# A change to a kernel

A Trainium2 kernel in raw Bass. Each change is traced through the code before it is run; then its result is given, and at the end why.

## The inputs

From the reference program:

~~~python
D_MODEL = 2048
BATCH = 1
SEQ = 256
DEPTH = 1
CHUNK = 64
N_BRANCH = 4
BRANCH_WIDTH = D_MODEL // 2
POOL_WIDTH = BRANCH_WIDTH
POOL_WINDOWS = (2, 4, 8, 16)
POOL_GROUP = POOL_WIDTH // len(POOL_WINDOWS)
SSD_INNER = BRANCH_WIDTH
SSD_HEADDIM = 64
SSD_HEADS = SSD_INNER // SSD_HEADDIM
SSD_STATE = 128
SSD_GROUPS = 4
SSD_HPG = SSD_HEADS // SSD_GROUPS
SSD_CONV = 4
SSD_CONV_DIM = SSD_INNER + 2 * SSD_GROUPS * SSD_STATE
SSD_NORM_GROUPS = SSD_GROUPS
HGRN_KDIM = 128
HGRN_HEADS = BRANCH_WIDTH // HGRN_KDIM
HGRN_VDIM = BRANCH_WIDTH // HGRN_HEADS
HGRN_KEY_WIDTH = HGRN_HEADS * HGRN_KDIM
HGRN_VAL_WIDTH = HGRN_HEADS * HGRN_VDIM
MEM_TOKENS = 256
MEM_HEADS = 4
MEM_WIDTH = BRANCH_WIDTH
MEM_HEAD_DIM = MEM_WIDTH // MEM_HEADS
IN_SPLITS = (POOL_WIDTH, SSD_INNER, SSD_CONV_DIM, SSD_HEADS,
             HGRN_KEY_WIDTH, HGRN_KEY_WIDTH, HGRN_VAL_WIDTH, HGRN_VAL_WIDTH,
             MEM_WIDTH, N_BRANCH * D_MODEL)
IN_COLS = sum(IN_SPLITS)
N_EXPERTS = 64
~~~

The reference program's inputs, by name, type and shape:

~~~text
x: float32 [1, 256, 2048]
mem: float32 [1, 256, 2048]
w_in: float32 [1, 2048, 17424]
conv_w: float32 [1, 4, 2048]
conv_b: float32 [1, 2048]
dt_bias: float32 [1, 16]
a_log: float32 [1, 16]
d_skip: float32 [1, 16]
ssd_norm: float32 [1, 1024]
pool_w: float32 [1, 4, 256, 256]
pool_scale: float32 [1, 1024]
hgrn_lb: float32 [1, 1024]
hgrn_norm: float32 [1, 128]
w_mem_kv: float32 [1, 2048, 2048]
w_branch: float32 [1, 4, 1024, 2048]
w_o: float32 [1, 2048, 2048]
ln1_g: float32 [1, 2048]
ln1_b: float32 [1, 2048]
w_router: float32 [1, 2048, 64]
router_bias: float32 [1, 64]
w_exp_gate: float32 [1, 64, 2048, 256]
w_exp_up: float32 [1, 64, 2048, 256]
w_exp_down: float32 [1, 64, 256, 2048]
w_sh_gate: float32 [1, 2048, 256]
w_sh_up: float32 [1, 2048, 256]
w_sh_down: float32 [1, 256, 2048]
ln2_g: float32 [1, 2048]
ln2_b: float32 [1, 2048]
~~~

## The kernel

This version passes the check below. Parts that the changes do not touch are left out, as marked.

~~~python
import concourse.bass as bass
from concourse import mybir
from concourse.alu_op_type import AluOpType as ALU
f32 = mybir.dt.float32
f32r = mybir.dt.float32r
i32 = mybir.dt.int32
u8 = mybir.dt.uint8
ACT = mybir.ActivationFunctionType
AX = mybir.AxisListType
P = 128
D = 2048
S = 256
TT = S // P
KT = D // P
PARTS = 4
UK, UC = 8, 256
# ... lines 17 to 19 left out
DBLK = D // UC
UM = 12
WC = 512
WK = 4
WBLK = D // WC
UW = 24
OUT_ORDER = ((0, 0), (0, 1), (0, 2), (1, 0), (1, 1), (1, 2), (0, 3), (1, 3),
             (2, 0), (2, 1), (2, 2), (2, 3), (3, 0), (3, 1), (3, 2), (3, 3))
N_X = 4
N_KV = 16
N_P0 = N_X + N_KV
N_M0 = N_P0 + PARTS * UP
N_O0 = N_M0 + DBLK * UM
# ... lines 33 to 38 stand in the diff
TOPK, GROUPS, TOPG = 8, 8, 4
PAIRS = E // 2
CAP = 64
ROUTED_SCALE = 2.5
MASK_SCORE = -1e4
FE = 256
# ... lines 45 to 50 left out
def build_trunk(nc, units, params, hnorm, wdt, dtb, alog, poolm, poolw, xtok, lnp, wrt, rbias, wgu, wd, out):
    base = 16512
    def at(name, kb, shape, dt=f32):
        return nc.alloc_sbuf_tensor_at(name, shape, dt, offset=base + int(kb * 1024))
    xhi = at("xhi", 0, [P, KT, S], f32r)
    xlo = at("xlo", 16, [P, KT, S], f32r)
    raw = [at(f"raw{s}", 32 + 8 * s, [P, UK * UC]) for s in range(RAW)]
    whi = [at(f"whi{s}", 56 + 8 * s, [P, UK * UC], f32r) for s in range(SPLIT)]
    wlo = [at(f"wlo{s}", 72 + 8 * s, [P, UK * UC], f32r) for s in range(SPLIT)]
    ident = at("ident", 88, [P, P])
    later = at("later", 88.5, [P, P])
    upto = at("upto", 89, [P, P])
    before = at("before", 89.5, [P, P])
    ones = at("ones", 90, [P, P])
# ... lines 65 to 104 left out
    up = tmp("up", [P, 4, 3 + S])
# ... lines 106 to 124 left out
    ghi = at("merged_hi", 112, [P, KT, S], f32r)
    glo = at("merged_lo", 128, [P, KT, S], f32r)
    sig = at("sig", 192, [P, 2, TT, WC])
    macc = at("macc", 200, [P, TT, WC])
    mtmp = at("mtmp", 204, [P, WC])
    htok = at("h", 144, [P, TT, D])
    lng = [at("ln1_gain", 96, [P, D]), at("ln2_gain", 0, [P, D])]
    lnb = [at("ln1_bias", 104, [P, D]), at("ln2_bias", 8, [P, D])]
    bns = at("bns", 204, [P, TT, 4, 6])
# ... lines 134 to 162 stand in the diff
    wgt = at("wgt", 206.25, [P, TT, EP])
    slots = at("slots", 94.75, [P, CAP])
# ... lines 165 to 171 stand in the diff
    pick = at("pick", 200, [P, TT, 4, CAP], f32r)
    pickw = at("pickw", 202, [P, TT, 2, CAP])
    pickT = at("pickT", 203, [P, TT, P], f32r)
    eth = at("eth", 90.5, [P, FE])
    eact = at("eact", 91.5, [P, FE])
    eactT = at("eactT", 92.5, [P, 2, P])
    pickwT = at("pickwT", 93.5, [P, TT * P])
    wslot = at("wslot", 207.5, [P, 1])
    bank = [nc.alloc_psum_tensor(f"bank{b}", [P, 512], f32) for b in range(8)]
    def sem(name):
        return nc.alloc_semaphore(name)
    raw_full = [sem(f"raw_full{s}") for s in range(RAW)]
    hi_done, lo_done, unit_used = sem("hi_done"), sem("lo_done"), sem("unit_used")
    par_in, const_ok, dt_in = sem("par_in"), sem("const_ok"), sem("dt_in")
    mem_read = sem("mem_read")
    lb_e, lb_x = sem("lb_ready"), sem("lb_exp")
# ... lines 188 to 193 left out
    def dense(pe, n, u, out_bank, act_hi, act_lo, kofs, first, last, tokens_stationary):
        hi, lo = whi[u % SPLIT], wlo[u % SPLIT]
        pe.wait_ge(lo_done, n + 1)
        m = None
        for t in range(2):
            for k in range(UK):
                wh, wl = (w[:, k * UC:(k + 1) * UC] for w in (hi, lo))
                xh, xl = act_hi[:, kofs + k, :], act_lo[:, kofs + k, :]
                for j, (w, x) in enumerate(((wh, xh), (wh, xl), (wl, xh))):
                    if tokens_stationary:
                        lhsT, rhs = x[:, t * P:(t + 1) * P], w
                    else:
                        lhsT, rhs = w[:, t * P:(t + 1) * P], x
                    m = nc.tensor.matmul(out_bank[:, t * UC:(t + 1) * UC], lhsT, rhs,
                                         start=first and t == 0 and k == 0 and j == 0,
                                         stop=last and k == UK - 1 and j == 2, skip_group_check=True)
        m.then_inc(unit_used, 1)
        return m
    def dense_wide(pe, n, u, banks, act_hi, act_lo, kofs, first, last):
        hi, lo = whi[u % SPLIT], wlo[u % SPLIT]
        pe.wait_ge(lo_done, n + 1)
        m = None
        for t in range(TT):
            for k in range(WK):
                wh, wl = (w[:, k * WC:(k + 1) * WC] for w in (hi, lo))
                xh, xl = (x[:, kofs + k, t * P:(t + 1) * P] for x in (act_hi, act_lo))
                for j, (x, w) in enumerate(((xh, wh), (xh, wl), (xl, wh))):
                    m = nc.tensor.matmul(banks[t][:, :], x, w, start=first and k == 0 and j == 0,
                                         stop=last and k == WK - 1 and j == 2)
        m.then_inc(unit_used, 1)
        return m
    names = ("u_ok pmix_in pw_in dp_ps dp_ok yp_ps yp_ok qm_ok vm_ok sc_ps nmx_ok p_ok pn_ok pt_ps pt_ok cx_ps cx_ok "
             "f_exp kk_ok qt_ok lev_ps lev_ok lev_k x_ps x_ok vh_ok gt_ok gs_ok o_ps osq_ok oss_ps ovar_ok osd_ok yh_ok "
             "up_ok cv_ok tc_ok xc_ok xtp_ps xt_ok cb_ps cb_ok ta_ok dec_ps dec_ok g_ok y_ps tz_ok y1_ok ysq_ok "
             "yss_ps yvar_ok ysd_ok ys_ok vch").split()
    s = {n: sem("part_" + n) for n in names}
    dt_ps, dt_e, dt_l, dt_a, dt_w = sem("dt_ps"), sem("dt_e"), sem("dt_l"), sem("dt_a"), sem("dt_w")
    upz = sem("up_zeroed")
# ... lines 232 to 239 stand in the diff
         "gu_free wslot_ok y_split pick_ok pickw_ok ga_ps xg_act xg_dve gu_ps th_ok a_ok ch at_ps at_ok pt_ps pt_ok y_ps y_ok "
         "sc_ps acc_ok zero round_end out_ok g2 d_free".split()}
    gu_full = [sem(f"expert_gu_full{c}") for c in range(4)]
    d_full = [sem(f"expert_d_full{c}") for c in range(2)]
    VC = 35
    def unit_wait(i, per, b, u):
        assert per % RAW == 0
        return (i * (per // RAW) + (b + u) // RAW + 1) * 16
# ... lines 248 to 250 left out
    def _(sp):
        for u in range(RAW):
            sp.dma_start(raw[u][:, :], units[u]).then_inc(raw_full[u], 16)
        sp.dma_start(wdt_raw[:, :], wdt).then_inc(dt_in, 16)
        sp.dma_start(par[:, :, :], params).then_inc(par_in, 16)
        sp.dma_start(hnw[:, 0:1], hnorm).then_inc(par_in, 16)
        sp.dma_start(dtbias[:, :], dtb).then_inc(par_in, 16)
        sp.dma_start(aneg[:, :], alog).then_inc(par_in, 16)
        with sp.Fori(1, N_UNITS // RAW) as r:
            for u in range(RAW):
                sp.wait_ge(hi_done, r * RAW + (u + 1 - RAW))
                sp.wait_ge(lo_done, r * RAW + (u + 1 - RAW))
                sp.dma_start(raw[u][:, :], units[r * RAW + u]).then_inc(raw_full[u], 16)
        def load_down(pair, it):
# ... lines 265 to 279 stand in the diff
        with sp.If(n_rounds > 1):
            with sp.Fori(1, n_rounds) as b:
                with sp.Fori(0, PAIRS) as pair:
                    load_pair(b * PAIRS + pair, pair)
        sp.wait_ge(ex["gu_free"], n_rounds * (4 * PAIRS) + START)
        sp.dma_start(lng[1][:, :], lnp[2].partition_broadcast(P)).then_inc(ex["g2"], 16)
        sp.dma_start(lnb[1][:, :], lnp[3].partition_broadcast(P)).then_inc(ex["g2"], 16)
        for t in range(TT):
            for c in range(2):
                sp.wait_ge(og["scaled_ok"], 4 * TT + t * 4 + c * 2 + 2)
                sl = slice(c * 1024, (c + 1) * 1024)
                sp.dma_start(out[t * P:(t + 1) * P, sl], acc[t][:, sl]).then_inc(ex["out_ok"], 16)
        sp.wait_ge(ex["out_ok"], 32 * TT)
# ... lines 293 to 297 left out
    def _(pool):
# ... lines 299 to 326 left out
        with pool.Fori(0, PARTS) as p:
            pool.wait_ge(s["cx_ps"], p + START)
            pool.wait_ge(mem_read, NH)
            pool.wait_ge(unit_used, 2 * NH)
            nc.gpsimd.tensor_copy(vm[:, :, :], vmem[:, :, bass.ts(p, UC)]).then_inc(s["vm_ok"], 1)
        for i, n in enumerate((0, 2, 3)):
# ... lines 333 to 343 left out
            nc.gpsimd.tensor_tensor(ylo[n][:, :, :], yT[:, n, :, :], yhi[n][:, :, :].bitcast(f32), ALU.subtract)\
                .then_inc(mg["y_lo"], 1)
        pool.dma_start(rbias_t[:, :], rbias.partition_broadcast(P)).then_inc(og["w_in"], 16)
        pool.wait_ge(unit_used, N_M0 + (WBLK - 1) * UW + 12 - N_X)
        for t in range(TT):
            pool.dma_start(htok[:, t, :], xtok[t * P:(t + 1) * P, :]).then_inc(og["x_in"], 16)
        pool.wait_ge(mg["block_ok"], 2 * WBLK + START)
        pool.wait_ge(unit_used, N_O0 - N_X)
# ... lines 352 to 362 stand in the diff
            pe.wait_ge(dt_w, 2)
            pe.wait_ge(lo_done, len(FIRST))
            for t in range(TT):
                for k in range(KT):
                    sl = slice(t * P, (t + 1) * P)
                    nc.tensor.matmul(bank[7][:, 32 * t:32 * t + 32], xhi[:, k, sl],
                                     wdt_st[:, k, :, :].rearrange("p a h -> p (a h)"), start=k == 0, stop=False,
                                     skip_group_check=True)
# ... lines 371 to 386 left out
        def part(p, last_part):
# ... lines 388 to 416 left out
            def level(l):
# ... lines 418 to 421 left out
                for h in range(2):
                    if l < LEVELS - 1:
                        for t in range(TT):
                            sl = slice(t * P, (t + 1) * P)
# ... lines 426 to 561 left out
        def merge_turn(b):
            pe.wait_ge(mg["sum_ok"], b + 1)
            for i in range(2):
# ... lines 565 to 568 left out
                m.then_inc(mg["tr_ps"], 1)
# ... lines 570 to 574 left out
        for u, (c, kc) in enumerate(OUT_ORDER):
            banks = (bank[0:2], bank[2:4], bank[4:6], bank[0:2])[c]
            if u == 0:
                pe.wait_ge(mg["gate_ok"], 8 * WBLK + START)
            if u == 3:
                merge_turn(WBLK - 1)
                pe.wait_ge(mg["mul_ok"], 8 * WBLK + START)
# ... lines 582 to 619 stand in the diff
                    b = bank[2 + i % 5]
                    if i >= 5:
                        pe.wait_ge(sh["acc_ok"], i - 4)
                    for f in range(2):
                        sl = slice(f * 1024 + c * 512, f * 1024 + (c + 1) * 512)
                        for jj, (a, w) in enumerate(((shi, whi), (slo, whi), (shi, wlo))):
# ... lines 626 to 638 stand in the diff
        pe.wait_ge(sh["acc_ok"], 8)
        n_rounds = pe.value_load(rounds[0:1, 0:1], min_val=1, max_val=4)
        with pe.Fori(0, n_rounds) as b:
            pe.wait_ge(tk["lo_ok"], TT)
            def gather_block(i, j, before):
                pe.wait_ge(ex[("xg_act", "xg_dve")[j % 2]], b * (2 * PAIRS + 4) + before + START)
                for k in range(2):
                    o = bank[j % 2][:, k * Q4:(k + 1) * Q4]
                    sl = slice((2 * i + k) * P, (2 * i + k + 1) * P)
                    for t in range(TT):
                        for x, h in enumerate((tok_hi, tok_lo)):
                            mi = nc.tensor.matmul(o, h[:, t, sl], pick[:, t, :, :].rearrange("p j s -> p (j s)"),
                                                  start=t == 0 and x == 0, stop=t == TT - 1 and x == 1)
                mi.then_inc(ex["ga_ps"], 1)
            def scatter(i, chunks):
                for j in chunks:
                    t, c = j // 4, j % 4
                    pe.wait_ge(ex["acc_ok"], b * (8 * PAIRS + 8) + i * 8 + max(0, j - 1) + START)
                    for x, y in enumerate((yehi, yelo)):
                        mi = nc.tensor.matmul(bank[6 + c % 2][:, :], pickT[:, t, :], y[:, c * 512:(c + 1) * 512],
                                              start=x == 0, stop=x == 1)
                    mi.then_inc(ex["sc_ps"], 1)
# ... lines 661 to 663 left out
            with pe.Fori(0, PAIRS // 4) as four:
                for u in range(4):
# ... lines 666 to 672 left out
                    for c in range(4):
                        pe.wait_ge(gu_full[c], it * 16 + 16)
                        for k in range(4):
                            for j in range(2):
                                mi = nc.tensor.matmul(bank[3][CAP * j:CAP * j + CAP, :],
# ... lines 678 to 689 left out
                    for f in range(2):
                        mi = nc.tensor.transpose(bank[2][:, f * P:(f + 1) * P], eact[:, f * P:(f + 1) * P], ident[:, :])
# ... lines 692 to 696 left out
                    for t in range(TT):
                        mi = nc.tensor.transpose(bank[2][:, S + t * P:S + (t + 1) * P],
# ... lines 699 to 719 left out
    def _(act):
        for n, what in enumerate(FIRST):
# ... lines 722 to 730 left out
        def hi(n, u, count):
            act.wait_ge(raw_full[u % RAW], count)
            act.wait_ge(unit_used, n - N_X - SPLIT + 1)
            nc.scalar.activation(whi[u % SPLIT][:, :], raw[u % RAW][:, :], ACT.Copy).then_inc(hi_done, 1)
# ... lines 735 to 850 left out
        nc.scalar.activation(yhi[1][:, :, :], yT[:, 1, :, :], ACT.Copy).then_inc(mg["y1_hi"], 1)
        with act.Fori(0, WBLK) as b:
            for u in range(4, UW + 5):
                if u > 4:
                    hi(b * UW + (N_M0 + u), N_M0 + u, unit_wait(b, UW, N_M0, u))
                if u in (5, 11, 17, 23):
                    n = u // 6
                    act.wait_ge(unit_used, b * UW + (N_M0 + 6 * n + 4 - N_X))
# ... lines 859 to 862 left out
                if u == UW + 4:
                    act.wait_ge(mg["y_lo"], 3)
                    act.wait_ge(mg["y1_lo"], 1)
                    for i in range(2):
                        act.wait_ge(mg["tr_ps"], b * 2 + (i + 1))
                        nc.scalar.activation(ghi[:, bass.ds(b * 4 + 2 * i, 2), :],
# ... lines 869 to 912 stand in the diff
            def gathered(buf, i, before):
                act.wait_ge(ex["ga_ps"], b * (4 * PAIRS + 8) + before + 1 + START)
                nc.scalar.activation(xg[buf][:, 2 * i:2 * i + 2, :], bank[0][:, :].rearrange("p (k s) -> p k s", k=2),
                                     ACT.Copy).then_inc(ex["xg_act"], 1)
            for j in range(0, 8, 2):
                gathered(0, j, j)
            with act.Fori(0, PAIRS // 4) as four:
                for u in range(4):
# ... lines 921 to 924 left out
                    nc.scalar.activation(eth[:, :], bank[3][:, 0:FE], ACT.Tanh, scale=0.5).then_inc(ex["th_ok"], 1)
# ... lines 926 to 937 left out
                    for c in range(4):
                        act.wait_ge(ex["y_ps"], it * 4 + (c + 1) + START)
                        nc.scalar.activation(yehi[:, c * 512:(c + 1) * 512], bank[(4, 5, 0, 1)[c]][:, :], ACT.Copy,
                                             scale=wslot[:, :]).then_inc(ex["y_ok"], 1)
        norm_part(1)
    @block.vector
    def _(dve):
        V = nc.vector
        def lo(u, n, dst=None, src_hi=None):
            dve.wait_ge(hi_done, n + 1)
            V.tensor_tensor(wlo[u % SPLIT][:, :], raw[u % RAW][:, :], whi[u % SPLIT][:, :].bitcast(f32),
                            ALU.subtract).then_inc(lo_done, 1)
        for n, what in enumerate(FIRST):
# ... lines 951 to 954 left out
            else:
                h, l, j = what
                sl = slice(UK * j, UK * j + UK)
# ... lines 958 to 1192 left out
        with dve.Fori(0, WBLK) as b:
            c = [0]
            def mstep(ins):
                c[0] += 1
                ins.then_inc(mg["ch"], 1)
                dve.wait_ge(mg["ch"], b * 5 + c[0])
            for u in range(4, UW + 5):
                if u > 4:
                    lo(N_M0 + u, b * UW + (N_M0 + u))
                if u in (7, 13, 19, 25):
                    n = u // 6 - 1
                    dve.wait_ge(unit_used, b * UW + (N_M0 + 6 * n + 6 - N_X))
                    for t in range(TT):
                        dve.wait_ge(mg["gate_ok"], b * 8 + (2 * n + t + 1) + START)
                        dst = macc[:, t, :] if n == 0 else mtmp[:, :]
# ... lines 1208 to 1210 left out
                        if n > 0:
                            ins = V.tensor_tensor(macc[:, t, :], macc[:, t, :], mtmp[:, :], ALU.add)
                            if n == 3 and t == TT - 1:
                                ins.then_inc(mg["sum_ok"], 1)
                                dve.wait_ge(mg["sum_ok"], b + 1)
                            else:
                                mstep(ins)
                if u == UW + 4:
                    for i in range(2):
                        dve.wait_ge(mg["hi_ok"], b * 2 + (i + 1))
                        ks = bass.ds(b * 4 + 2 * i, 2)
                        V.scalar_tensor_tensor(glo[:, ks, :], bank[6 + i][:, :].rearrange("p (k t) -> p k t", k=2), 0.5,
                                               ghi[:, ks, :].bitcast(f32), ALU.mult, ALU.subtract)\
                            .then_inc(mg["block_ok"], 1)
            assert c[0] == 5
        def residual(c, units):
            dve.wait_ge(unit_used, N_O0 + units - N_X)
            for t in range(TT):
# ... lines 1229 to 1240 stand in the diff
            ins.then_inc(rt["ch"], 1)
            dve.wait_ge(rt["ch"], lch[0])
        def chunk_stats(src, c):
            for t in range(TT):
                lstep(V.bn_stats(bns[:, t, c, :], src[t][:, c * 512:(c + 1) * 512]))
        def norm_stats(k):
            for t in range(TT):
                lstep(V.bn_aggr(bna[:, t, :], bns[:, t, :, :]))
            V.tensor_scalar(bnr[:, :, 0:1], bna[:, :, 1:2], EPS, None, ALU.add).then_inc(og["stats_ok"], 1)
            dve.wait_ge(og["sd_ok"], k + 1)
            lstep(V.reciprocal(bnr[:, :, 2:3], bnr[:, :, 1:2]))
        def norm_scale(k, t, sl):
# ... lines 1253 to 1304 stand in the diff
        lstep(V.tensor_tensor(gcmp[:, :, :, :], ga, gb, ALU.is_equal))
        lstep(V.tensor_tensor(gcmp[:, :, :, :], gcmp[:, :, :, :],
                              glt[:, :, :].unsqueeze(1).broadcast_to([P, TT, GROUPS, GROUPS]), ALU.mult))
        lstep(V.tensor_tensor(gcmp2[:, :, :, :], ga, gb, ALU.is_gt))
        lstep(V.tensor_tensor(gcmp[:, :, :, :], gcmp[:, :, :, :], gcmp2[:, :, :, :], ALU.add))
        lstep(V.tensor_reduce(gpen[:, :, :], gcmp[:, :, :, :], AX.X, ALU.add))
        lstep(V.tensor_scalar(gmask[:, :, :], gpen[:, :, :], float(TOPG), None, ALU.is_lt))
# ... lines 1312 to 1316 left out
        for t in range(TT):
            lstep(V.max(top8[:, t, :], masked[:, t, :]))
            lstep(V.match_replace(repl[:, t, :], top8[:, t, :], masked[:, t, :], -3e38))
        V.tensor_tensor(sel[:, :, :], masked[:, :, :], repl[:, :, :], ALU.not_equal).then_inc(rt["sel_ok"], 1)
        def acc_start(chunks):
            for i in chunks:
                j, t, cc = i // 4, i // 2 % 2, i % 2
                dve.wait_ge(sh["dps"], i + 1)
# ... lines 1325 to 1350 stand in the diff
        n_rounds = dve.value_load(rounds[0:1, 0:1], min_val=1, max_val=4)
        with dve.Fori(0, n_rounds) as b:
            def choose(g):
                r = rank[:, :, bass.ds(g * 4, 4)].unsqueeze(3).broadcast_to([P, TT, 4, CAP])
                sl = slots[:, :].unsqueeze(1).unsqueeze(1).broadcast_to([P, TT, 4, CAP])
                V.tensor_tensor(pick[:, :, :, :], sl, r, ALU.is_equal).then_inc(ex["pick_ok"], 1)
            def weigh(g):
                r = rank[:, :, bass.ds(g * 2, 2)].unsqueeze(3).broadcast_to([P, TT, 2, CAP])
                w = wgt[:, :, bass.ds(g * 2, 2)].unsqueeze(3).broadcast_to([P, TT, 2, CAP])
                sl = slots[:, :].unsqueeze(1).unsqueeze(1).broadcast_to([P, TT, 2, CAP])
                V.tensor_tensor(pickw[:, :, :, :], sl, r, ALU.is_equal).then_inc(ex["round_end"], 1)
                dve.wait_ge(ex["round_end"], b * (PAIRS + 2) + (g + 1))
                V.tensor_tensor(pickw[:, :, :, :], pickw[:, :, :, :], w, ALU.mult).then_inc(ex["pickw_ok"], 1)
            def gathered(buf, i, before):
                dve.wait_ge(ex["ga_ps"], b * (4 * PAIRS + 8) + before + 1 + START)
                V.tensor_copy(xg[buf][:, 2 * i:2 * i + 2, :], bank[1][:, :].rearrange("p (k s) -> p k s", k=2))\
                    .then_inc(ex["xg_dve"], 1)
            def add_out(i, chunks):
                for j in chunks:
                    t, c = j // 4, j % 4
                    dve.wait_ge(ex["sc_ps"], b * (8 * PAIRS + 8) + (i * 8 + j + 1))
                    a = acc[t][:, c * 512:(c + 1) * 512]
# ... lines 1373 to 1386 stand in the diff
                    it = b * PAIRS + pair
                    buf, half = 1 - u // 2, u % 2
                    dve.wait_ge(ex["th_ok"], it + 1)
                    dve.wait_ge(ex["at_ps"], it + START)
                    V.scalar_tensor_tensor(eact[:, :], eth[:, :], 1.0, bank[3][:, 0:FE], ALU.add, ALU.mult)\
                        .then_inc(ex["ch"], 1)
                    dve.wait_ge(ex["ch"], it + 1)
                    V.scalar_tensor_tensor(eact[:, :], eact[:, :], 0.5, bank[3][:, FE:2 * FE], ALU.mult, ALU.mult)\
                        .then_inc(ex["a_ok"], 1)
# ... lines 1396 to 1404 left out
                    for c in range(4):
                        dve.wait_ge(ex["y_ok"], it * 4 + (c + 1) + START)
                        sl = slice(c * 512, (c + 1) * 512)
                        V.scalar_tensor_tensor(yelo[:, sl], bank[(4, 5, 0, 1)[c]][:, :], wslot[:, :],
                                               yehi[:, sl].bitcast(f32), ALU.mult, ALU.subtract).then_inc(ex["y_split"], 1)
# ... lines 1410 to 1416 left out
            V.tensor_scalar(rank[:, :, :], rank[:, :, :], float(CAP), None, ALU.subtract).then_inc(ex["round_end"], 1)
# ... lines 1418 to 1429 left out
def _wide(w):
    return w.reshape(WK, P, WC).transpose(1, 0, 2).reshape(P, WK * WC)
def _wide_columns(w):
    return [_wide(w[k:k + WK * P]) for k in range(0, w.shape[0], WK * P)]
def _columns(w):
    return [_unit(w[k:k + UK * P]) for k in range(0, w.shape[0], UK * P)]
def kernel(**inputs):
# ... lines 1437 to 1440 left out
    w_in, w_branch = v["w_in"][0], v["w_branch"][0]
# ... lines 1442 to 1446 left out
    units = []
# ... lines 1448 to 1450 left out
    for p in range(PARTS):
        for o in (o_mem, o_pool, o_f, o_q, o_xbc):
            units += _columns(w_in[:, o + p * UC:o + (p + 1) * UC])
        o_b, o_c = o_xbc + W + p * P, o_xbc + W + W // 2 + p * P
        units += _columns(np.concatenate([w_in[:, o_b:o_b + P], w_in[:, o_c:o_c + P]], axis=1))
        for o in (o_g, o_i, o_z):
            units += _columns(w_in[:, o + p * UC:o + (p + 1) * UC])
    for b in range(WBLK):
        sl = slice(b * WC, (b + 1) * WC)
# ... lines 1460 to 1467 stand in the diff
    params = np.zeros((P, PARTS, NP), np.float32)
    for p in range(PARTS):
        for t, c in enumerate((p * UC, p * UC + P, W + p * P, W + W // 2 + p * P)):
            params[:, p, 4 * t:4 * t + 4] = v["conv_w"][0][:, c:c + P].T
            params[:, p, 16 + t] = v["conv_b"][0][c:c + P]
        for j in range(2):
            c = p * UC + j * P
# ... lines 1475 to 1510 left out
~~~

## The check

Each version is built for the chip and then run in the instruction-level simulator with its race detector on. The run must end, and the outputs must be finite and agree with the reference within bounds. A version can fail by a data race, a semaphore race, a deadlock, NaN or inf, wrong values, a read of memory that it has not written, or a refusal by the build. The simulator fills memory that was never written with NaN and refuses most reads of bytes that still belong to an earlier tile.

## Change 1, to the kernel above

~~~diff
--- before.py
+++ after.py
@@ -33,6 +33,9 @@
 N_S0 = N_O0 + 2 * DBLK
 N_D0 = N_S0 + 4
 N_UNITS = N_D0 + 2
+LAST = (("o", 0), ("o", 1), ("o", 2), ("o", 3), ("o", 4), ("o", 5), ("s", 0), ("o", 6), ("o", 7), ("s", 1), ("o", 8),
+        ("o", 9), ("s", 2), ("o", 10), ("o", 11), ("s", 3), ("o", 12), ("o", 13), ("o", 14), ("o", 15), ("d", 0), ("d", 1))
+AT = {w: N_O0 + i for i, w in enumerate(LAST)}
 START = 1
 RAW, SPLIT = 3, 2
 E = 64
@@ -134,29 +137,29 @@
     bna = at("bna", 204.25, [P, TT, 2])
     bnr = at("bnr", 204.5, [P, TT, 4])
     wrt_raw = at("wrt_raw", 192, [P, KT, E])
-    wrt_st = at("wrt_stacked", 196, [P, KT, 2 * E], f32r)
     hhi = at("hhi", 112, [P, KT, S], f32r)
     hlo = at("hlo", 128, [P, KT, S], f32r)
-    stack_id = at("stack_id", 95.5, [P, E])
-    rsum = at("rsum", 104.5, [P, S])
-    sth = at("sth", 96, [P, 2 * S])
-    sact = at("sact", 98, [P, 2 * S])
-    shi = at("shi", 100, [P, 2, S], f32r)
-    slo = at("slo", 102, [P, 2, S], f32r)
+    hT = at("hT", 128, [P, KT, S])
+    s_hi = [at(f"s_hi{j}", (0, 16, 160, 176)[j], [P, UK * UC], f32r) for j in range(4)]
+    s_lo = [at(f"s_lo{j}", (8, 24, 168, 184)[j], [P, UK * UC], f32r) for j in range(4)]
+    sth = at("sth", 112, [P, 2 * S])
+    sact = at("sact", 114, [P, 2 * S])
+    shi = at("shi", 116, [P, 2, S], f32r)
+    slo = at("slo", 118, [P, 2, S], f32r)
     EE = [P, TT, E]
-    score, choice, masked, repl, sel, wsel, rtmp = (at(f"router{j}", 105.5 + j * 0.5, EE) for j in range(7))
-    gmax = at("gmax", 109, [P, TT, GROUPS, 8])
-    gsum = at("gsum", 109.5, [P, TT, GROUPS])
-    gcmp = at("gcmp", 109.75, [P, TT, GROUPS, GROUPS])
-    gcmp2 = at("gcmp2", 110.25, [P, TT, GROUPS, GROUPS])
-    gmask = at("gmask", 110.75, [P, TT, GROUPS])
-    gpen = at("gpen", 111, [P, TT, GROUPS])
-    top8 = at("top8", 111.25, [P, TT, 8])
-    wsum = at("wsum", 111.5, [P, TT, 2])
+    score, choice, masked, repl, sel, wsel, rtmp = (at(f"router{j}", 90.5 + j * 0.5, EE) for j in range(7))
+    gmax = at("gmax", 94, [P, TT, GROUPS, 8])
+    gsum = at("gsum", 200, [P, TT, GROUPS])
+    gcmp = at("gcmp", 200.25, [P, TT, GROUPS, GROUPS])
+    gcmp2 = at("gcmp2", 200.75, [P, TT, GROUPS, GROUPS])
+    gmask = at("gmask", 201.25, [P, TT, GROUPS])
+    gpen = at("gpen", 201.5, [P, TT, GROUPS])
+    top8 = at("top8", 201.75, [P, TT, 8])
+    wsum = at("wsum", 202, [P, TT, 2])
     rbias_t = at("router_bias", 95.25, [P, E])
     glt = at("group_before", 95, [P, GROUPS, GROUPS])
     acc = [at("acc0", 32, [P, D]), at("acc1", 192, [P, D])]
-    tok_hi = at("h_tok_hi", 128, [P, TT, D], f32r)
+    tok_hi = at("h_tok_hi", 96, [P, TT, D], f32r)
     tok_lo = at("h_tok_lo", 144, [P, TT, D], f32r)
     EP = E + 8
     rank = at("rank", 205.5, [P, TT, EP])
@@ -165,7 +168,7 @@
     rounds = at("rounds", 207.25, [P, 1], i32)
     rcnt = at("rcnt", 207.3125, [P, 4])
     wgu_t = [at(f"wgu{c}", (0, 16, 160, 176)[c], [P, 2, 4, 2 * FE]) for c in range(4)]
-    wd_t = [at("wd0", 112, [P, 2, D]), at("wd1", 96, [P, 2, D])]
+    wd_t = [at("wd0", 128, [P, 2, D]), at("wd1", 112, [P, 2, D])]
     xg = [at(f"xg{j}", 40 + 16 * j, [P, KT, Q4]) for j in range(2)]
     yehi = at("ye_hi", 72, [P, D], f32r)
     yelo = at("ye_lo", 80, [P, D], f32r)
@@ -232,8 +235,8 @@
     dt_chain = sem("dt_chain")
     mg = {n: sem("merge_" + n) for n in "y1_hi y1_lo y_hi y_lo gate_ok mul_ok block_ok ch sum_ok tr_ps hi_ok".split()}
     og = {n: sem("out_" + n) for n in
-         "x_in res_ok ln_in stats_ok sd_ok nrm_ok scaled_ok tr_ps hi_ok lo_ok ln_ch w_in whi_ok wlo_ok".split()}
-    rt = {n: sem("router_" + n) for n in "ps sum_ok lg_ps exp_ok sel_ok rk_ps ch rounds_ok ready".split()}
+         "x_in res_ok ln_in stats_ok sd_ok nrm_ok scaled_ok tr_ps ht_ok hi_ok lo_ok ln_ch w_in".split()}
+    rt = {n: sem("router_" + n) for n in "ps exp_ok sel_ok rk_ps ch rounds_ok ready".split()}
     tk = {n: sem("tokens_" + n) for n in "alpha_ok hi_ok lo_ok".split()}
     sh = {n: sem("shared_" + n) for n in "th_ok a_ok hi_ok lo_ok acc_ok ch dps".split()}
     ex = {n: sem("expert_" + n) for n in
@@ -265,15 +268,19 @@
             for c in range(2):
                 if it is not None:
                     sp.wait_ge(ex["d_free"] if c == 0 else ex["y_ps"], (it if c == 0 else it * 4) + START)
+                elif c == 1:
+                    sp.wait_ge(sh["dps"], 8)
                 sp.dma_start(wd_t[c][:, :, :], wd[pair, c]).then_inc(d_full[c], 16)
         def load_pair(it, pair):
             for c in range(4):
                 sp.wait_ge(ex["gu_free"], it * 4 + (c - 3) + START)
                 sp.dma_start(wgu_t[c][:, :, :, :], wgu[pair, c]).then_inc(gu_full[c], 16)
             load_down(pair, it)
-        sp.wait_ge(sh["dps"], 8)
+        for c in range(4):
+            sp.wait_ge(unit_used, N_S0 + c + 1 - N_X)
+            sp.dma_start(wgu_t[c][:, :, :, :], wgu[0, c]).then_inc(gu_full[c], 16)
+        load_down(0, None)
         sp.wait_ge(rt["rounds_ok"], 1)
-        load_down(0, None)
         with sp.Fori(1, PAIRS) as pair:
             load_pair(pair, pair)
         n_rounds = sp.value_load(rounds[0:1, 0:1], min_val=1, max_val=4)
@@ -352,11 +359,6 @@
         pool.dma_start(wrt_raw[:, :, :], wrt).then_inc(og["w_in"], 16)
         pool.dma_start(lng[0][:, :], lnp[0].partition_broadcast(P)).then_inc(og["ln_in"], 16)
         pool.dma_start(lnb[0][:, :], lnp[1].partition_broadcast(P)).then_inc(og["ln_in"], 16)
-        for t in range(TT):
-            pool.wait_ge(tk["alpha_ok"], TT)
-            pool.wait_ge(tk["hi_ok"], t + 1)
-            nc.gpsimd.tensor_tensor(tok_lo[:, t, :], htok[:, t, :], tok_hi[:, t, :].bitcast(f32), ALU.subtract)\
-                .then_inc(tk["lo_ok"], 1)
     @block.tensor
     def _(pe):
         def dt_mm():
@@ -582,38 +584,67 @@
             if c == 3 and kc == 0:
                 pe.wait_ge(og["res_ok"], 2 + START)
             pe.wait_ge(mg["block_ok"], 2 * (kc + 1) + START)
-            dense_wide(pe, N_O0 + u, N_O0 + u, banks, ghi, glo, WK * kc, kc == 0, kc == 3)
-        for k2 in range(KT // 2):
+            dense_wide(pe, AT["o", u], N_O0 + u, banks, ghi, glo, WK * kc, kc == 0, kc == 3)
+        def turn(k2):
             b = bank[3 + k2 % 4]
             pe.wait_ge(og["scaled_ok"], (k2 // 2 + 1) * TT)
             if k2 >= 4:
-                pe.wait_ge(og["lo_ok"], k2 - 3)
+                pe.wait_ge(og["hi_ok"], k2 - 3)
             for j in range(2):
                 for t in range(TT):
                     k = 2 * k2 + j
                     mi = nc.tensor.transpose(b[:, j * S + t * P:j * S + (t + 1) * P], htok[:, t, k * P:(k + 1) * P], ident[:, :])
             mi.then_inc(og["tr_ps"], 1)
-        pe.wait_ge(og["lo_ok"], KT // 2)
-        pe.wait_ge(og["wlo_ok"], 1)
-        for k in range(KT):
-            for j, xx in enumerate((hhi, hlo)):
-                mi = nc.tensor.matmul(bank[7][:, 0:S], wrt_st[:, k, :], xx[:, k, :], start=k == 0 and j == 0,
-                                      stop=k == KT - 1 and j == 1)
-        mi.then_inc(rt["ps"], 1)
-        for c in range(2):
-            for j in range(2):
-                n = N_S0 + 2 * c + j
-                dense(pe, n, n, bank[c], hhi, hlo, UK * j, j == 0, j == 1, False)
-            if c == 0:
-                pe.wait_ge(rt["sum_ok"], 1)
+        def logits(c):
+            pe.wait_ge(og["w_in"], 32)
+            pe.wait_ge(og["ht_ok"], 2 * c + 2)
+            for k in range(4 * c, 4 * c + 4):
                 for t in range(TT):
-                    mi = nc.tensor.matmul(bank[7][:, S + t * E:S + (t + 1) * E], rsum[:, t * P:(t + 1) * P], stack_id[:, :],
-                                          start=True, stop=True)
-                mi.then_inc(rt["lg_ps"], 1)
+                    mi = nc.tensor.matmul(bank[(7, 2)[t]][:, 0:E], hT[:, k, t * P:(t + 1) * P], wrt_raw[:, k, :],
+                                          start=k == 0, stop=k == KT - 1)
+            mi.then_inc(rt["ps"], 1)
+        def shared(u, t, ks):
+            j, out_bank = u // 2, bank[u % 2]
+            pe.wait_ge(og["lo_ok"], 4 * j + 4)
+            pe.wait_ge(lo_done, AT["s", u] + 1)
+            for k in ks:
+                wh, wl = (w[:, k * UC + t * P:k * UC + (t + 1) * P] for w in (s_hi[u], s_lo[u]))
+                xh, xl = hhi[:, UK * j + k, :], hlo[:, UK * j + k, :]
+                for i, (w, x) in enumerate(((wh, xh), (wh, xl), (wl, xh))):
+                    mi = nc.tensor.matmul(out_bank[:, t * UC:(t + 1) * UC], w, x, start=j == 0 and t == 0 and k == 0 and i == 0,
+                                          stop=j == 1 and k == UK - 1 and i == 2, skip_group_check=True)
+            if t == TT - 1 and ks[-1] == UK - 1:
+                mi.then_inc(unit_used, 1)
+        every = range(UK)
+        for k2 in range(4):
+            turn(k2)
+        logits(0)
+        turn(4)
+        turn(5)
+        logits(1)
+        logits(2)
+        pe.wait_ge(og["res_ok"], 8 + START)
+        shared(0, 0, every)
+        turn(6)
+        turn(7)
+        shared(0, 1, every[:4])
+        logits(3)
+        shared(0, 1, every[4:])
+        for u in range(1, 3):
+            for t in range(TT):
+                shared(u, t, every)
+        shared(3, 0, every)
+        pe.wait_ge(rt["sel_ok"], 1)
+        nc.tensor.matmul(bank[7][:, 0:E], before[:, :], sel[:, 0, :], start=True, stop=True)
+        nc.tensor.matmul(bank[7][:, E:2 * E], before[:, :], sel[:, 1, :], start=True, stop=False)
+        nc.tensor.matmul(bank[7][:, E:2 * E], ones[:, :], sel[:, 0, :], start=False, stop=True)
+        nc.tensor.matmul(bank[7][:, 2 * E:3 * E], ones[:, :], sel[:, 0, :], start=True, stop=False)
+        nc.tensor.matmul(bank[7][:, 2 * E:3 * E], ones[:, :], sel[:, 1, :], start=False, stop=True).then_inc(rt["rk_ps"], 1)
+        shared(3, 1, every)
         pe.wait_ge(sh["lo_ok"], 1)
         for j in range(2):
             n = N_D0 + j
-            pe.wait_ge(lo_done, n + 1)
+            pe.wait_ge(lo_done, AT["d", j] + 1)
             for t in range(TT):
                 for c in range(2):
                     i = 4 * j + 2 * t + c
@@ -626,13 +657,6 @@
                             mi = nc.tensor.matmul(b[:, :], a[:, f, t * P:(t + 1) * P], w[n % SPLIT][:, sl],
                                                   start=f == 0 and jj == 0, stop=f == 1 and jj == 2)
                     mi.then_inc(sh["dps"], 1)
-                    if i == 5:
-                        pe.wait_ge(rt["sel_ok"], 1)
-                        nc.tensor.matmul(bank[7][:, 0:E], before[:, :], sel[:, 0, :], start=True, stop=True)
-                        nc.tensor.matmul(bank[7][:, E:2 * E], before[:, :], sel[:, 1, :], start=True, stop=False)
-                        nc.tensor.matmul(bank[7][:, E:2 * E], ones[:, :], sel[:, 0, :], start=False, stop=True)
-                        nc.tensor.matmul(bank[7][:, 2 * E:3 * E], ones[:, :], sel[:, 0, :], start=True, stop=False)
-                        nc.tensor.matmul(bank[7][:, 2 * E:3 * E], ones[:, :], sel[:, 1, :], start=False, stop=True).then_inc(rt["rk_ps"], 1)
         pe.wait_ge(sh["dps"], 8)
         pe.sem_inc(unit_used, 2)
         pe.wait_ge(rt["rounds_ok"], 1)
@@ -869,44 +893,46 @@
                                              bank[6 + i][:, :].rearrange("p (k t) -> p k t", k=2), ACT.Copy, scale=0.5)\
                             .then_inc(mg["hi_ok"], 1)
         act.wait_ge(unit_used, N_O0 - N_X)
-        for u in range(5, 16):
-            n = N_O0 + u
-            hi(n, n, (n // RAW + 1) * 16)
-            if u % 4 == 1:
-                act.dma_start(wgu_t[u // 4 - 1][:, :, :, :], wgu[0, u // 4 - 1]).then_inc(gu_full[u // 4 - 1], 16)
-        act.dma_start(wgu_t[3][:, :, :, :], wgu[0, 3]).then_inc(gu_full[3], 16)
+        def hi_last(what, j):
+            n = AT[what, j]
+            act.wait_ge(raw_full[n % RAW], (n // RAW + 1) * 16)
+            if what == "o":
+                act.wait_ge(unit_used, N_O0 + j - N_X - SPLIT + 1)
+                dst = whi[(N_O0 + j) % SPLIT]
+            elif what == "s":
+                dst = s_hi[j]
+            else:
+                act.wait_ge(unit_used, N_S0 - 1 + j - N_X)
+                dst = whi[(N_D0 + j) % SPLIT]
+            nc.scalar.activation(dst[:, :], raw[n % RAW][:, :], ACT.Copy).then_inc(hi_done, 1)
+        for what, j in LAST[5:-2]:
+            hi_last(what, j)
         def norm_part(k):
             act.wait_ge(og["stats_ok"], k + 1)
             nc.scalar.activation(bnr[:, :, 1:2], bnr[:, :, 0:1], ACT.Sqrt).then_inc(og["sd_ok"], 1)
-        act.wait_ge(og["w_in"], 32)
-        nc.scalar.activation(wrt_st[:, :, 0:E], wrt_raw[:, :, :], ACT.Copy).then_inc(og["whi_ok"], 1)
         norm_part(0)
+        nc.scalar.activation(bnr[:, :, 3:4], bnr[:, :, 1:2], ACT.Exp)
         for k2 in range(KT // 2):
             act.wait_ge(og["tr_ps"], k2 + 1)
-            nc.scalar.activation(hhi[:, 2 * k2:2 * k2 + 2, :], bank[3 + k2 % 4][:, :].rearrange("p (k t) -> p k t", k=2),
-                                 ACT.Copy).then_inc(og["hi_ok"], 1)
-        for n in (N_S0, N_S0 + 1):
-            hi(n, n, (n // RAW + 1) * 16)
-        act.wait_ge(rt["ps"], 1)
-        nc.scalar.activation(rsum[:, :], bank[7][:, 0:S], ACT.Copy).then_inc(rt["sum_ok"], 1)
+            b = bank[3 + k2 % 4][:, :].rearrange("p (k t) -> p k t", k=2)
+            nc.scalar.activation(hT[:, 2 * k2:2 * k2 + 2, :], b, ACT.Copy).then_inc(og["ht_ok"], 1)
+            nc.scalar.activation(hhi[:, 2 * k2:2 * k2 + 2, :], b, ACT.Copy).then_inc(og["hi_ok"], 1)
+            if k2 == 1:
+                hi_last("d", 0)
+        act.wait_ge(rt["ps"], 4)
+        for t in range(TT):
+            nc.scalar.activation(score[:, t, :], bank[(7, 2)[t]][:, 0:E], ACT.Exp, scale=-1.0).then_inc(rt["exp_ok"], 1)
+        hi_last("d", 1)
         act.wait_ge(og["scaled_ok"], 4 * TT)
+        for t in range(TT):
+            nc.scalar.activation(tok_hi[:, t, :], htok[:, t, :], ACT.Copy).then_inc(tk["hi_ok"], 1)
         nc.scalar.activation(acc[1][:, :], htok[:, 1, :], ACT.Copy, scale=ALPHA).then_inc(tk["alpha_ok"], 1)
-        for n in (N_S0 + 2, N_S0 + 3):
-            hi(n, n, (n // RAW + 1) * 16)
-        act.wait_ge(rt["lg_ps"], 1)
-        nc.scalar.activation(score[:, :, :], bank[7][:, S:S + TT * E].rearrange("p (t e) -> p t e", t=TT), ACT.Exp,
-                             scale=-1.0).then_inc(rt["exp_ok"], 1)
-        hi(N_D0, N_D0, (N_D0 // RAW + 1) * 16)
-        act.wait_ge(unit_used, N_D0 - 2 - N_X)
+        act.wait_ge(unit_used, N_S0 + 3 - N_X)
         nc.scalar.activation(sth[:, :], bank[0][:, :], ACT.Tanh, scale=0.5).then_inc(sh["th_ok"], 1)
-        act.wait_ge(lo_done, N_D0)
+        act.wait_ge(lo_done, AT["s", 3] + 1)
         nc.scalar.activation(acc[0][:, :], htok[:, 0, :], ACT.Copy, scale=ALPHA).then_inc(tk["alpha_ok"], 1)
-        hi(N_D0 + 1, N_D0 + 1, ((N_D0 + 1) // RAW + 1) * 16)
         act.wait_ge(sh["a_ok"], 1)
         nc.scalar.activation(shi[:, :, :], sact[:, :].rearrange("p (c t) -> p c t", c=2), ACT.Copy).then_inc(sh["hi_ok"], 1)
-        act.wait_ge(unit_used, N_D0 - N_X)
-        for t in range(TT):
-            nc.scalar.activation(tok_hi[:, t, :], htok[:, t, :], ACT.Copy).then_inc(tk["hi_ok"], 1)
         act.wait_ge(rt["rounds_ok"], 1)
         n_rounds = act.value_load(rounds[0:1, 0:1], min_val=1, max_val=4)
         with act.Fori(0, n_rounds) as b:
@@ -1229,12 +1255,12 @@
                 hs = htok[:, t, c * WC:(c + 1) * WC]
                 V.scalar_tensor_tensor(hs, hs, ALPHA, bank[(0, 2, 4, 0)[c] + t][:, :], ALU.mult, ALU.add)\
                     .then_inc(og["res_ok"], 1)
-        for u in range(5, 16):
-            lo(N_O0 + u, N_O0 + u)
-            if u == 8:
-                dve.wait_ge(og["x_in"], 16 * TT)
-            if u in (8, 9, 13):
-                residual(*{8: (0, 7), 9: (1, 8), 13: (2, 12)}[u])
+        def lo_last(what, j):
+            n = AT[what, j]
+            h, l = {"o": (whi[(N_O0 + j) % SPLIT], wlo[(N_O0 + j) % SPLIT]), "s": (s_hi[j % 4], s_lo[j % 4]),
+                    "d": (whi[(N_D0 + j) % SPLIT], wlo[(N_D0 + j) % SPLIT])}[what]
+            dve.wait_ge(hi_done, n + 1)
+            V.tensor_tensor(l[:, :], raw[n % RAW][:, :], h[:, :].bitcast(f32), ALU.subtract).then_inc(lo_done, 1)
         lch = [0]
         def lstep(ins):
             lch[0] += 1
@@ -1253,52 +1279,45 @@
             v = (htok[:, t, :], acc[t])[k][:, sl]
             lstep(V.scalar_tensor_tensor(v, v, bna[:, t, 0:1], lng[k][:, sl], ALU.subtract, ALU.mult))
             V.scalar_tensor_tensor(v, v, bnr[:, t, 2:3], lnb[k][:, sl], ALU.mult, ALU.add).then_inc(og["scaled_ok"], 1)
-        dve.wait_ge(og["res_ok"], 6 + START)
-        for c in range(3):
-            chunk_stats([htok[:, t, :] for t in range(TT)], c)
-        dve.wait_ge(og["whi_ok"], 1)
-        V.tensor_tensor(wrt_st[:, :, E:2 * E], wrt_raw[:, :, :], wrt_st[:, :, 0:E].bitcast(f32), ALU.subtract)\
-            .then_inc(og["wlo_ok"], 1)
-        lstep(V.tensor_tensor(stack_id[:, :], ident[:, 0:E], ident[:, E:2 * E], ALU.add))
+        for what, j in LAST[5:-2]:
+            lo_last(what, j)
+            if what == "o" and j == 8:
+                dve.wait_ge(og["x_in"], 16 * TT)
+            if what == "o" and j in (8, 9, 13):
+                c = (8, 9, 13).index(j)
+                residual(c, (7, 8, 12)[c])
+                dve.wait_ge(og["res_ok"], 2 * c + 2 + START)
+                chunk_stats([htok[:, t, :] for t in range(TT)], c)
         residual(3, 16)
         dve.wait_ge(og["res_ok"], DBLK + START)
         chunk_stats([htok[:, t, :] for t in range(TT)], 3)
         norm_stats(0)
         dve.wait_ge(og["ln_in"], 32)
-        def h_low(k2):
-            dve.wait_ge(og["hi_ok"], k2 + 1)
-            sl = slice(2 * k2, 2 * k2 + 2)
-            V.tensor_tensor(hlo[:, sl, :], bank[3 + k2 % 4][:, :].rearrange("p (k t) -> p k t", k=2),
-                            hhi[:, sl, :].bitcast(f32), ALU.subtract).then_inc(og["lo_ok"], 1)
+        def h_low(c):
+            dve.wait_ge(rt["ps"], c + 1)
+            for k2 in (2 * c, 2 * c + 1):
+                dve.wait_ge(og["hi_ok"], k2 + 1)
+                sl = slice(2 * k2, 2 * k2 + 2)
+                V.tensor_tensor(hlo[:, sl, :], hT[:, sl, :], hhi[:, sl, :].bitcast(f32), ALU.subtract).then_inc(og["lo_ok"], 1)
         for c in range(4):
             for t in range(TT):
                 norm_scale(0, t, slice(c * 512, (c + 1) * 512))
-            if c > 0:
-                h_low(2 * c - 2)
-                h_low(2 * c - 1)
-        h_low(6)
-        h_low(7)
-        for n in (N_S0, N_S0 + 1):
-            lo(n, n)
-        for n in (N_S0 + 2, N_S0 + 3):
-            lo(n, n)
+            if c == 2:
+                h_low(0)
+                h_low(1)
+        h_low(2)
+        lstep(V.memset(rank[:, :, :], -1000.0))
+        lstep(V.memset(wgt[:, :, :], 0.0))
+        lo_last("d", 0)
+        h_low(3)
         dve.wait_ge(og["w_in"], 32)
-        dve.wait_ge(rt["exp_ok"], 1)
+        dve.wait_ge(rt["exp_ok"], TT)
         lstep(V.tensor_scalar(score[:, :, :], score[:, :, :], 1.0, None, ALU.add))
         lstep(V.reciprocal(score[:, :, :], score[:, :, :]))
         lstep(V.tensor_tensor(choice[:, :, :], score[:, :, :], rbias_t[:, :].unsqueeze(1).broadcast_to(EE), ALU.add))
         for t in range(TT):
             for g in range(GROUPS):
                 lstep(V.max(gmax[:, t, g, :], choice[:, t, g * 8:(g + 1) * 8]))
-        lo(N_D0, N_D0)
-        dve.wait_ge(sh["th_ok"], 1)
-        lstep(V.scalar_tensor_tensor(sact[:, :], sth[:, :], 1.0, bank[0][:, :], ALU.add, ALU.mult))
-        dve.wait_ge(unit_used, N_D0 - N_X)
-        V.scalar_tensor_tensor(sact[:, :], sact[:, :], 0.5, bank[1][:, :], ALU.mult, ALU.mult).then_inc(sh["a_ok"], 1)
-        dve.wait_ge(sh["hi_ok"], 1)
-        V.tensor_tensor(slo[:, :, :], sact[:, :].rearrange("p (c t) -> p c t", c=2), shi[:, :, :].bitcast(f32),
-                        ALU.subtract).then_inc(sh["lo_ok"], 1)
-        lo(N_D0 + 1, N_D0 + 1)
         lstep(V.tensor_tensor(gsum[:, :, :], gmax[:, :, :, 0], gmax[:, :, :, 1], ALU.add))
         ga = gsum[:, :, :].unsqueeze(2).broadcast_to([P, TT, GROUPS, GROUPS])
         gb = gsum[:, :, :].unsqueeze(3).broadcast_to([P, TT, GROUPS, GROUPS])
@@ -1325,26 +1344,34 @@
                 sl = slice(j * 1024 + cc * 512, j * 1024 + (cc + 1) * 512)
                 dve.wait_ge(tk["alpha_ok"], TT)
                 V.tensor_tensor(acc[t][:, sl], acc[t][:, sl], bank[2 + i % 5][:, :], ALU.add).then_inc(sh["acc_ok"], 1)
-        dve.wait_ge(rt["ps"], 1)
-        acc_start(range(4))
         dve.wait_ge(rt["sel_ok"], 1)
         lstep(V.tensor_tensor(wsel[:, :, :], score[:, :, :], sel[:, :, :], ALU.mult))
         lstep(V.tensor_reduce(wsum[:, :, 0:1], wsel[:, :, :], AX.X, ALU.add))
         lstep(V.reciprocal(wsum[:, :, 1:2], wsum[:, :, 0:1]))
-        lstep(V.memset(rank[:, :, :], -1000.0))
-        lstep(V.memset(wgt[:, :, :], 0.0))
         for t in range(TT):
             lstep(V.tensor_scalar(wgt[:, t, 0:E], wsel[:, t, :], wsum[:, t, 1:2], ROUTED_SCALE, ALU.mult, ALU.mult))
+        lo_last("d", 1)
+        dve.wait_ge(sh["th_ok"], 1)
+        lstep(V.scalar_tensor_tensor(sact[:, :], sth[:, :], 1.0, bank[0][:, :], ALU.add, ALU.mult))
         dve.wait_ge(rt["rk_ps"], 1)
         lstep(V.tensor_scalar(rtmp[:, :, :], bank[7][:, 0:2 * E].rearrange("p (t e) -> p t e", t=TT), 1000.0, None, ALU.add))
         lstep(V.tensor_tensor(rtmp[:, :, :], rtmp[:, :, :], sel[:, :, :], ALU.mult))
         lstep(V.tensor_scalar(rank[:, :, 0:E], rtmp[:, :, :], 1000.0, None, ALU.subtract))
+        dve.wait_ge(unit_used, N_D0 - N_X)
+        V.scalar_tensor_tensor(sact[:, :], sact[:, :], 0.5, bank[1][:, :], ALU.mult, ALU.mult).then_inc(sh["a_ok"], 1)
         lstep(V.tensor_reduce(rcnt[:, 0:1], bank[7][:, 2 * E:3 * E], AX.X, ALU.max))
         lstep(V.tensor_scalar(rcnt[:, 1:2], rcnt[:, 0:1], float(CAP), None, ALU.is_gt))
         lstep(V.tensor_scalar(rcnt[:, 2:3], rcnt[:, 0:1], float(2 * CAP), rcnt[:, 1:2], ALU.is_gt, ALU.add))
         lstep(V.tensor_scalar(rcnt[:, 3:4], rcnt[:, 0:1], float(3 * CAP), rcnt[:, 2:3], ALU.is_gt, ALU.add))
         V.tensor_scalar(rounds[:, 0:1], rcnt[:, 3:4], 1.0, None, ALU.add).then_inc(rt["rounds_ok"], 1)
-        acc_start(range(4, 8))
+        dve.wait_ge(sh["hi_ok"], 1)
+        V.tensor_tensor(slo[:, :, :], sact[:, :].rearrange("p (c t) -> p c t", c=2), shi[:, :, :].bitcast(f32),
+                        ALU.subtract).then_inc(sh["lo_ok"], 1)
+        dve.wait_ge(tk["alpha_ok"], TT)
+        for t in range(TT):
+            dve.wait_ge(tk["hi_ok"], t + 1)
+            V.tensor_tensor(tok_lo[:, t, :], htok[:, t, :], tok_hi[:, t, :].bitcast(f32), ALU.subtract).then_inc(tk["lo_ok"], 1)
+            acc_start(range(3 * t, 3 + 5 * t))
         dve.wait_ge(sh["acc_ok"], 8)
         dve.wait_ge(rt["rounds_ok"], 1)
         dve.wait_ge(unit_used, N_UNITS - N_X)
@@ -1373,14 +1400,14 @@
                     V.tensor_tensor(a, a, bank[6 + c % 2][:, :], ALU.add).then_inc(ex["acc_ok"], 1)
             dve.wait_ge(ex["ga_ps"], b * (4 * PAIRS + 8) + START)
             choose(0)
+            for j in range(1, 8, 2):
+                gathered(0, j, j)
+            choose(1)
             dve.wait_ge(ex["pt_ps"], b * PAIRS + START)
             weigh(0)
             V.memset(yehi[:, :].bitcast(f32), 0.0).then_inc(ex["zero"], 1)
             V.memset(yelo[:, :].bitcast(f32), 0.0).then_inc(ex["zero"], 1)
             V.memset(pickT[:, :, :].bitcast(f32), 0.0).then_inc(ex["zero"], 1)
-            for j in range(1, 8, 2):
-                gathered(0, j, j)
-            choose(1)
             with dve.Fori(0, PAIRS // 4) as four:
                 for u in range(4):
                     pair = four * 4 + u
@@ -1460,8 +1487,13 @@
         for n in range(4):
             units += _wide_columns(w_in[:, o_gate + n * D:o_gate + (n + 1) * D][:, sl])
             units += _wide_columns(w_branch[n][:, sl])
-    units += [_wide(v["w_o"][0][kc * WK * P:(kc + 1) * WK * P, c * WC:(c + 1) * WC]) for c, kc in OUT_ORDER]
-    units += _columns(v["w_sh_gate"][0]) + _columns(v["w_sh_up"][0])
+    gate, up = _columns(v["w_sh_gate"][0]), _columns(v["w_sh_up"][0])
+    for what, j in LAST[:-2]:
+        if what == "o":
+            c, kc = OUT_ORDER[j]
+            units.append(_wide(v["w_o"][0][kc * WK * P:(kc + 1) * WK * P, c * WC:(c + 1) * WC]))
+        else:
+            units.append((gate, up)[j % 2][j // 2])
     for c in range(2):
         w = v["w_sh_down"][0][:, c * 1024:(c + 1) * 1024]
         units.append(w.reshape(2, P, 1024).transpose(1, 0, 2).reshape(P, UK * UC))
~~~

### Trace

1. The diff, hunk by hunk.
 - `LAST`/`AT`: new load order for the tail (o, s, d units).
 - Layout: `wrt_st`, `stack_id`, `rsum` go. `hT` shares 128 to 144 KB with `hlo`. `s_hi`/`s_lo` sit at 0 to 32 and 160 to 192, `sth` to `slo` at 112 to 120, router tiles at 90.5 to 94.5 and 200 to 202. `tok_hi` is at 96, `wd0` at 128, `wd1` at 112.
 - Semaphores: `ht_ok` is added; `whi_ok`, `wlo_ok`, `sum_ok`, `lg_ps` go.
 - SP now loads `wgu[0]` behind `unit_used`. Pool loses `tok_lo`.
 - PE: `turn`, `logits` (banks 7 and 2), `shared` (banks 0 and 1), rank matmuls moved.
 - ACT: `hi_last`, the `hT` copies, a new Exp on `bnr`, exp per token tile, `tok_hi` earlier.
 - DVE: `lo_last`, reordered residual/stats, `h_low`, router and `tok_lo`; `gathered` moves before the memsets.
 - Host: units are packed in `LAST` order.

2. Do the raw slots match the reordered units? The host walks `LAST[:-2]` and then the two down units, and `raw[n % RAW]` uses n = `AT`. Nine column groups of two units give UP = 18, so N_O0 = 20+72+96 = 188 and N_UNITS = 210, divisible by 3. The merge loop's tail splits o0 to o4 at 188 to 192, the same as `AT`. Both engines continue with `LAST[5:-2]`, d0, d1, so `hi_done` and `lo_done` rise in load order.

3. Can the split slots be overwritten early? PE consumes o0 to o15 and then s0 to s3, so `N_O0 + j - N_X - SPLIT + 1` means o(j-2) was used. For d0 the wait `N_S0 - 1 - N_X` means o14 was used, and d1's means o15; the parities agree. s0 goes into old xhi after `act.wait_ge(unit_used, N_O0 - N_X)`, when all merge matmuls have finished. No slot is overwritten early.

4. Does the o phase hang? Residual 0 needs seven o units, and PE asks for `res_ok` only at o12. Residual 2 after o13's low part needs twelve used, and o13's high part already needed o11. Each `chunk_stats` follows its `res_ok` wait, so this chain advances.

5. `hT` and `hlo` share bytes: does the low part overwrite unread data? `h_low(c)` opens with `dve.wait_ge(rt["ps"], c + 1)`, after `logits(c)`. Running it: turns 0 to 3 need scaled_ok 2 and 4. Then come logits 0, turns 4 and 5 (scaled_ok 6, hi_ok 1 and 2), and logits 1 and 2. DVE runs h_low 0 and 1 after its third norm chunk, giving lo_ok 4 for `shared(0, 0)`. The fourth chunk then feeds turns 6 and 7; logits 3 gives ps 4 for `h_low(3)`, and lo_ok reaches 8. There is no cycle.

6. PSUM. Turn k2 >= 4 waits `hi_ok, k2 - 3`, the second of ACT's two reads of that bank. Bank 2 held residual 1, long read before `scaled_ok`. `shared(0, 0)` follows `res_ok, 8 + START`, so residual 3 has left banks 0 and 1. One start clears each bank, the second column half then overwrites where its bits are clear, and u = 2 and 3 accumulate. Rank matmuls overwrite bank 7 after `sel_ok`, which follows both exp reads. Down chunks in banks 2 to 6 follow `sh["lo_ok"]`.

7. SBUF reuse. `sth` to `slo` cover hhi k 0 to 7, while u = 2 and 3 read k 8 to 15; ACT waits `N_S0 + 3 - N_X`. `wgu_t[c]` covers s_hi/s_lo[c] exactly and waits `N_S0 + c + 1 - N_X`. `wd0` over hlo follows all four of those waits; `wd1` waits `sh["dps"], 8`. `acc[1]` over `wrt_raw` follows `rt["ps"], 4`. `acc[0]` lies on raw[0], holding o15 (n = 207). The printed `lo_done` wait for s3 does not itself cover o15, but `unit_used >= N_S0+3-N_X` does, through PE. `tok_hi` over gain and bias follows `scaled_ok` 8.

8. Tail order. `sel_ok` needs the logits; th_ok follows shared 2, rk_ps follows shared(3,0), and a_ok follows shared(3,1). Then hi_ok, lo_ok and the down matmuls follow. `acc_start` covers range(0,3) and range(3,8), eight in all; PE's i = 5 needs acc_ok 1, available from the first. `tok_lo` in place waits `alpha_ok` and `hi_ok`, so htok's ACT readers have finished. In the expert round, `gathered(0, 7, 7)` waits for the last gather before `choose(1)` rewrites pick.

9. New ACT neighbours: `norm_part(0)` issues `activation(bnr[:, :, 1:2], bnr[:, :, 0:1], ACT.Sqrt).then_inc(og["sd_ok"], 1)`, and directly behind it comes `nc.scalar.activation(bnr[:, :, 3:4], bnr[:, :, 1:2], ACT.Exp)`. Does anything hold the read until the write lands? Column 1 is written by the first and read by the second, 2 elements per partition. ACT has no `act.wait_ge(og["sd_ok"], 1)` between them; only DVE waits on `sd_ok`, before its reciprocal. The `stats_ok` wait lies before Sqrt.

10. Can queue order close that? ACT is strict FIFO, but issue order is not completion. The Trainium skill's VectorE page reports that a same-engine read-after-write without a semaphore reads stale data, names a ScalarE accumulator output used as the next op's `scale` too, and says the vendor compiler gives such an edge a semaphore. The kernel does likewise on DVE: `lstep` waits on its own increment, and `weigh` waits `round_end` before rereading `pickw`. The Exp result in column 3 has no printed reader, so values would survive, but the access to column 1 stays unordered. Whether left-out ACT code has such a bare pair cannot be seen.

11. Weighing: slots, counts, banks and reused bytes in the tail are closed by the quoted waits, and no hang appears. The one open access is Exp reading `bnr[:, :, 1:2]` directly behind the Sqrt that writes it, present on every run. A race detector that treats ACT's pipeline as this code treats DVE's should report it at the first norm. The forecast is a data race, with doubt remaining over whether ACT's own queue is taken as ordered.

Verdict before the run: it fails with a data race (chance of passing: 36 in 100).

### Result

The version failed with a data race.

~~~text
RaceCondition: Single-core race (core 0)
READ(bnr_134) without proper synchronization with prior op WRITE(bnr_134) which is Activation instruction #367, but this READ is only synchronized with Activation instructions through #366.
Prior Instruction I-7124 : ACT Activation wait:S[out_stats_ok]>=1 out=[dt.float32@bnr_134_set+1:[[8, 128], [4, 2]]] in=[dt.float32@bnr_134_set:[[8, 128], [4, 2]], 0, 1, 0] func=ActivationFunctionType.Sqrt  update:S[out_sd_ok]++1
Current Instruction I-7125 : ACT Activation out=[dt.float32@bnr_134_set+3:[[8, 128], [4, 2]]] in=[dt.float32@bnr_134_set+1:[[8, 128], [4, 2]], 0, 1, 0] func=ActivationFunctionType.Exp 
~~~

## Trying a fix

Steps 9 and 10 found this fault: I-7125, the Exp, reads column 1 of `bnr` while I-7124, the Sqrt, is ACT instruction #367 and only #366 is covered. The repair must hold Exp until Sqrt's own `sd_ok` increment; that keeps the early Exp and its input. No other such bare pair shows in the printed ACT lines.

~~~diff
--- before.py
+++ after.py
@@ -912,4 +912,5 @@
             nc.scalar.activation(bnr[:, :, 1:2], bnr[:, :, 0:1], ACT.Sqrt).then_inc(og["sd_ok"], 1)
         norm_part(0)
+        act.wait_ge(og["sd_ok"], 1)
         nc.scalar.activation(bnr[:, :, 3:4], bnr[:, :, 1:2], ACT.Exp)
         for k2 in range(KT // 2):
~~~

`norm_part(0)` raises `sd_ok` to 1 when Sqrt completes, so the new wait orders the read behind the write. Nothing Sqrt needs lies behind that wait, and `norm_part(1)` increments only much later, so no hang or count error arises. The remaining risk is a second fault that the early stop hid, in the reused SBUF ranges or the reordered tail; the trace found those waits closed, which makes a pass likely. Chance of passing: 77 in 100.

The patched version passed the check.

The pass confirms that ACT's own wait on `sd_ok` cures the race and that the check finds no second fault; the patched version was not run on a chip. The early Exp stays, and only its overlap with Sqrt is given up. "The repair must hold Exp until Sqrt's own `sd_ok` increment" is too strong: Exp could read `bnr[:, :, 0:1]`, already covered by the `stats_ok` wait.

## Why change 1 failed

The deciding rule, from the message, is that ACT's queue order does not order a read after the engine's own previous write. Before the change, the printed reader of column 1 was DVE's reciprocal, behind its `sd_ok` wait.

On a chip Exp could read stale bytes (not run), but only column 3, which no printed line reads, would differ.

The trace in hindsight. Right cause, not only right outcome. Step 9 decided it by finding no wait of ACT's own between the two instructions, and step 10 supplied the rule that issue order is not completion. Both hold.

The result settles step 11's doubt whether the checker takes ACT's queue as ordered: it does not. The patched version's pass also shows that the remaining tail, steps 2 to 8, meets no objection in the check. Step 10's remark on left-out ACT code left that question open and decided nothing.

To carry over. When an instruction is added to the ScalarE queue, even one whose result looks unused, compare its inputs with the outputs of the instructions before it on that queue. Where they meet, look for an explicit drain of ScalarE between the two, or for a wait by ScalarE between them that the producer's completion must precede, on the producer's own semaphore or on one raised only after it.
